# A change to a kernel

A Trainium2 kernel in Tile. Each change is traced through the code before it is run; then its result is given, and at the end why.

## The inputs

From the reference program:

~~~python
D_MODEL = 2048
BATCH = 1
SEQ = 256
DEPTH = 1
SSM_WIDTH = D_MODEL // 2
SSM_GROUP = 16
SSM_GROUPS = SSM_WIDTH // SSM_GROUP
SSM_STATE = 64
ATTN_WIDTH = D_MODEL - SSM_WIDTH
HEAD_DIM = 128
N_HEADS = ATTN_WIDTH // HEAD_DIM
DILATED_BRANCHES = ((128, 1), (512, 4), (2048, 16))
FFN_HIDDEN = ((8 * D_MODEL + 3 * 256 - 1) // (3 * 256)) * 256
IN_PROJ_WIDTH = SSM_WIDTH + 3 * ATTN_WIDTH
N_MOD = 6
DT_MIN = 1e-3
DT_MAX = 1e-1
NORM_EPS = 1e-6
MASK_VALUE = -1e30
kernel_name = "hybrid_s5_dilated_alibi_block"
_drawn_inputs = setup_inputs
def setup_inputs(seed: int = 0) -> dict:
    key = jax.random.key(seed)
    ks = jax.random.split(key, 24)
    f32 = jnp.float32
    nrm = lambda k, shape, s: jax.random.normal(k, shape, f32) * s
    D, G, N, C = D_MODEL, SSM_GROUPS, SSM_STATE, SSM_GROUP
    x = jax.random.normal(ks[0], (BATCH, SEQ, D), f32)
    c = jax.random.normal(ks[1], (BATCH, D), f32)
    w_ada = nrm(ks[2], (DEPTH, D, N_MOD * D), 0.5 * D ** -0.5)
    b_ada = nrm(ks[3], (DEPTH, N_MOD * D), 0.05)
    norm1_w = 1.0 + nrm(ks[4], (DEPTH, D), 0.02)
    w_in = nrm(ks[5], (DEPTH, D, IN_PROJ_WIDTH), D ** -0.5)
    ssm_a_re = -0.5 + nrm(ks[6], (DEPTH, G, N), 0.01)
    ssm_a_im = jnp.pi * jnp.arange(N, dtype=f32)[None, None, :] + nrm(ks[7], (DEPTH, G, N), 0.01)
    ssm_log_dt = jax.random.uniform(ks[8], (DEPTH, G), f32, math.log(DT_MIN), math.log(DT_MAX))
    ssm_b_re = nrm(ks[9], (DEPTH, G, N, C), (2 * C) ** -0.5)
    ssm_b_im = nrm(ks[10], (DEPTH, G, N, C), (2 * C) ** -0.5)
    ssm_c_re = nrm(ks[11], (DEPTH, G, C, N), (2 * N) ** -0.5)
    ssm_c_im = nrm(ks[12], (DEPTH, G, C, N), (2 * N) ** -0.5)
    ssm_d = nrm(ks[13], (DEPTH, G, C), 1.0)
    ssm_w_glu = nrm(ks[14], (DEPTH, SSM_WIDTH, SSM_WIDTH), SSM_WIDTH ** -0.5)
    q_norm_w = 1.0 + nrm(ks[15], (DEPTH, HEAD_DIM), 0.02)
    k_norm_w = 1.0 + nrm(ks[16], (DEPTH, HEAD_DIM), 0.02)
    w_out = nrm(ks[17], (DEPTH, D, D), D ** -0.5)
    norm2_w = 1.0 + nrm(ks[18], (DEPTH, D), 0.02)
    w_ffn_gate = nrm(ks[19], (DEPTH, D, FFN_HIDDEN), D ** -0.5)
    w_ffn_up = nrm(ks[20], (DEPTH, D, FFN_HIDDEN), D ** -0.5)
    w_ffn_down = nrm(ks[21], (DEPTH, FFN_HIDDEN, D), FFN_HIDDEN ** -0.5)
    return {"x": x, "c": c, "w_ada": w_ada, "b_ada": b_ada, "norm1_w": norm1_w,
            "w_in": w_in, "ssm_a_re": ssm_a_re, "ssm_a_im": ssm_a_im,
            "ssm_log_dt": ssm_log_dt, "ssm_b_re": ssm_b_re, "ssm_b_im": ssm_b_im,
            "ssm_c_re": ssm_c_re, "ssm_c_im": ssm_c_im, "ssm_d": ssm_d,
            "ssm_w_glu": ssm_w_glu, "q_norm_w": q_norm_w, "k_norm_w": k_norm_w,
            "w_out": w_out, "norm2_w": norm2_w, "w_ffn_gate": w_ffn_gate,
            "w_ffn_up": w_ffn_up, "w_ffn_down": w_ffn_down}
def setup_inputs(seed=0):
    import zlib
    import numpy as np
    out = dict(_drawn_inputs(seed))
    spreads = {}
    factors = {'norm1_w': 8.0,
     'ssm_a_re': 64.0,
     'ssm_a_im': 64.0,
     'ssm_log_dt': 64.0,
     'ssm_b_re': 64.0,
     'ssm_b_im': 64.0,
     'ssm_c_re': 64.0,
     'ssm_c_im': 64.0,
     'q_norm_w': 8.0,
     'k_norm_w': 8.0,
     'norm2_w': 8.0}
    for name, (base, spread) in spreads.items():
        noise = np.random.default_rng([zlib.crc32(name.encode()), seed]).standard_normal(out[name].shape)
        drawn = base * np.exp(spread * noise) if base else spread * noise
        out[name] = __import__('jax').numpy.asarray(drawn.astype(out[name].dtype))
    for name, factor in factors.items():
        out[name] = (out[name] * factor).astype(out[name].dtype)
    return out
~~~

## The kernel

This version passes the check below. Parts that the changes do not touch are left out, as marked.

~~~python
import math
from contextlib import ExitStack
import concourse.bass as bass
import concourse.tile as tile
from concourse import mybir
F32 = mybir.dt.float32
F32R = mybir.dt.float32r
I32 = mybir.dt.int32
AF = mybir.ActivationFunctionType
ALU = mybir.AluOpType
AX = mybir.AxisListType
PSUM = bass.MemoryType.PSUM
D = 2048
# ... lines 14 to 19 stand in the diff
               ("wq", 1), ("wk", 1), ("are", 32), ("aim", 32), ("ldt", 32), ("d", 32), ("id", 128)):
    COLS[_n] = (_w, _w + _k)
    _w += _k
NSM = _w
def body(tc, sm, tabs, bc, brow, x, wada, wg2, win, wglu, wout, wgate, wup, wdown, out):
    nc = tc.nc
    V, A, PE, G, SP = nc.vector, nc.scalar, nc.tensor, nc.gpsimd, nc.sync
    es = ExitStack()
    pool = lambda name, bufs=1, **k: es.enter_context(tc.tile_pool(name=name, bufs=bufs, **k))
    const = pool("const")
    ring = pool("ring")
    act = pool("act")
    xp = pool("xp")
    acc_p = pool("accp", space=PSUM)
    ms_p = pool("msp", space=PSUM)
# ... lines 35 to 41 stand in the diff
    ident = col("id")
    ones = const.tile([128, 128], F32, name="ones")
    V.memset(ones, 1.0)
    def rsqrt(pool_, v, n, tag):
        y = pool_.tile([128, n], F32, name="rsy" + tag)
        t = pool_.tile([128, n], F32, name="rst" + tag)
        V.tensor_scalar(out=y.bitcast(I32), in0=v.bitcast(I32), scalar1=1, scalar2=None, op0=ALU.arith_shift_right)
        V.tensor_scalar(out=y.bitcast(I32), in0=y.bitcast(I32), scalar1=-1, scalar2=0x5F3759DF, op0=ALU.mult, op1=ALU.add)
        for _ in range(4):
            V.tensor_tensor(out=t, in0=y, in1=y, op=ALU.mult)
            V.tensor_tensor(out=t, in0=t, in1=v, op=ALU.mult)
# ... lines 53 to 66 stand in the diff
    def mm_tok(ps, lhs, hl, j, first, last):
        hi, lo = hl
        for t in range(2):
            for n, (a, w) in enumerate(((0, hi), (0, lo), (1, hi))):
                PE.matmul(ps[:, t], lhsT=lhs(a, t), rhs=w[:, j], start=first and n == 0, stop=last and n == 2)
    s1 = ExitStack()
# ... lines 73 to 82 stand in the diff
    V.tensor_scalar(out=sc_t, in0=sc_t, scalar1=0.5, scalar2=0.5, op0=ALU.mult, op1=ALU.add)
    V.tensor_tensor(out=cs, in0=sc_t, in1=col("c"), op=ALU.mult)
# ... lines 85 to 119 stand in the diff
                PE.matmul(ps[32 * q:32 * q + 32], lhsT=c32[:, kc], rhs=wt[:, j], start=kc < 4, stop=kc >= 12)
            if h < 7:
                yield
        kind, b = divmod(blk, 4)
        ev = T2([128, 512], "adaev")
        A.copy(ev, ps)
        cols = slice(b * 4, b * 4 + 4)
# ... lines 127 to 133 stand in the diff
        else:
            pc = ms([128, 4], "adac")
            for j in range(4):
                PE.matmul(pc[:, j:j + 1], lhsT=ev[:, j * 128:(j + 1) * 128], rhs=ones[:, 0:1], start=True, stop=True)
            if kind in (0, 3):
                n, bn = ("sh1", "bsh1") if kind == 0 else ("sh2", "bsh2")
                V.tensor_tensor(out=gcol[n][:, cols], in0=pc, in1=col(bn)[:, cols], op=ALU.add)
            else:
                n, bn, wn = ("g1", "bsc1", "w1") if kind == 1 else ("g2", "bsc2", "w2")
                V.tensor_tensor(out=gcol[n][:, cols], in0=pc, in1=col(bn)[:, cols], op=ALU.add)
                V.scalar_tensor_tensor(out=gcol[n][:, cols], in0=gcol[n][:, cols], scalar=1.0, in1=col(wn)[:, cols],
                                       op0=ALU.add, op1=ALU.mult)
        yield
# ... lines 147 to 154 stand in the diff
        V.tensor_tensor(out=o, in0=a, in1=b, op=op)
    def ts(o, a, s1_, s2_, o0, o1=None):
        if o1 is None:
            V.tensor_scalar(out=o, in0=a, scalar1=s1_, scalar2=None, op0=o0)
        else:
            V.tensor_scalar(out=o, in0=a, scalar1=s1_, scalar2=s2_, op0=o0, op1=o1)
    dt_ = SC("dt"); ard = SC("ard"); th = SC("th"); tmpa = SC("ta"); tmpb = SC("tb"); tmpc = SC("tc"); tmpd = SC("td")
# ... lines 162 to 247 stand in the diff
                pb = pw[:, 1:4, r, pr].rearrange("p k q -> p q k").unsqueeze(3).to_broadcast([128, 4, 3, 16])
                tt(dst[:, e], pb, Bb, ALU.mult)
# ... lines 250 to 274 stand in the diff
                pb = pw[:, 1:5, r, pr].rearrange("p k q -> p q k").unsqueeze(3).to_broadcast([128, 4, 4, 16])
                tt(dst[:, e], pb, Cb, ALU.mult)
# ... lines 277 to 282 stand in the diff
        for Q in range(4):
            V.scalar_tensor_tensor(out=T[96:128, Q, 3], in0=ident[96:128, 96:128], scalar=col("d")[96:128, 4 * m + Q:4 * m + Q + 1],
                                   in1=pk[96:128, Q], op0=ALU.mult, op1=ALU.add)
        for i in range(3):
# ... lines 287 to 300 stand in the diff
                f = el[:, l, r, pr].unsqueeze(1).unsqueeze(3).to_broadcast([128, 2, 4, n])
                tt(dst[:, :, :, 0:n], E[:, :, :, 0:n], f, ALU.mult)
            tt(E[:, 0, :, n:2 * n], ea[:, 0, :, 0:n], eb[:, 1, :, 0:n], ALU.subtract)
# ... lines 304 to 313 stand in the diff
            ts(tmp[:, k], xnT[kc // 8][:, kc % 8], gcol["g1"][:, kc:kc + 1], gcol["sh1"][:, kc:kc + 1], ALU.mult, ALU.add)
# ... lines 315 to 323 stand in the diff
                        w = slice(c * 128, c * 128 + 128)
# ... lines 325 to 333 stand in the diff
            for i in range(4):
                src = uacc[b][32 * Q:32 * Q + 32].rearrange("p m (j i) -> p m i j", i=4)[:, :, i]
                (A.copy if (Q * 4 + i) % 2 else V.tensor_copy)(U[32 * i:32 * i + 32, 4 * b:4 * b + 4, Q], src)
    yT = [P8([128, 4, 2, 256], f"yT{i}", F32R) for i in range(2)]
    def ssm_batch(m):
        wv, te = wv_t[m], te_t[m]
        Vt = wv[:, 1]
        T = te[:, 0:512].rearrange("p (q r c) -> p q r c", q=4, r=4)
        E = te[:, 512:1024].rearrange("p (e q j) -> p e q j", e=2, q=4)
        S = ms([128, 2, 4, 64], "S")
# ... lines 344 to 371 stand in the diff
            for r in range(4):
                PE.matmul(yq[:, r], lhsT=T[:, Q, r], rhs=U[:, m, Q], start=r == 0, stop=False, skip_group_check=True,
                          tile_position=(0, 32 * Q))
            for r in range(4):
# ... lines 376 to 388 stand in the diff
        A.mul(dst[:, 0], yf, 0.5)
        V.scalar_tensor_tensor(out=dst[:, 1], in0=yf, scalar=0.5, in1=dst[:, 0].bitcast(F32), op0=ALU.mult, op1=ALU.subtract)
    dct = p1.tile([128, 2, 384], F32, name="dct")
# ... lines 392 to 398 stand in the diff
        psv = ps.rearrange("p t (h e) -> p t h e", h=4)
        A.activation(sq, psv, AF.Square)
        ssq = p2.tile([128, 8], F32, name="ssq", bufs=2)
# ... lines 402 to 410 stand in the diff
            tp = ms([128, 2, 256], "qtp")
            for h2 in range(2):
                for t in range(2):
# ... lines 414 to 489 stand in the diff
                    w = slice(c * 128, c * 128 + 128)
                    for n, (wt, a) in enumerate(((hl[0], 0), (hl[0], 1), (hl[1], 0))):
                        PE.matmul(z[:, c], lhsT=wt[:, j, w], rhs=yT[kc // 4][:, kc % 4, a], start=(kc == 0 and n == 0 and c % 2 == 0),
                                  stop=(kc == 7 and n == 2), skip_group_check=True)
            step()
        th_ = T4([128, 4, 256], "zth")
        A.activation(th_, z, AF.Tanh, scale=0.5)
        yy = T4([128, 4, 256], "zy")
        tt(yy, yT[nb][:, :, 0].bitcast(F32), yT[nb][:, :, 1].bitcast(F32), ALU.add)
        V.scalar_tensor_tensor(out=yy, in0=th_, scalar=1.0, in1=yy, op0=ALU.add, op1=ALU.mult)
        mt = act.tile([128, 4, 2, 256], F32R, name="mixS", tag="act", bufs=4)
        A.mul(mt[:, :, 0], yy, 0.5)
        V.scalar_tensor_tensor(out=mt[:, :, 1], in0=yy, scalar=0.5, in1=mt[:, :, 0].bitcast(F32), op0=ALU.mult, op1=ALU.subtract)
        mix.append(mt)
    x1 = [xp.tile([128, D], F32, name=f"x1{t}", tag="x", bufs=2) for t in range(2)]
# ... lines 505 to 511 stand in the diff
                mm_tok(ps, lambda a, t: src[:, kc % 4, a, t * 128:(t + 1) * 128], hl, j, kc == 0, kc == 15)
            step()
    def wout_post(ps, nb):
        ns = slice(nb * 512, nb * 512 + 512)
        for t in range(2):
            tmp = T2([128, 512], "xg")
            tt(tmp, ps[:, t], gate1["t"][:, ns], ALU.mult)
            tt(x1[t][:, ns], tmp, x1[t][:, ns], ALU.add)
            j2 = T2([128, 512], "xsq")
            A.activation(j2, x1[t][:, ns], AF.Square, accum_out=ss2[:, t, nb:nb + 1])
    ps0 = acc([128, 2, 512], "wo")
# ... lines 523 to 530 stand in the diff
    wout_part(ps0, 0, range(4, 6))
    wout_part(ps1, 1, range(4, 6))
    wout_part(ps0, 0, range(6, 8))
    wout_post(ps0, 0)
    wout_part(ps1, 1, range(6, 8))
    wout_post(ps1, 1)
    for _ in ada:
        pass
    for nb in (2, 3):
        ps = acc([128, 2, 512], "wo")
        wout_part(ps, nb, range(8))
        wout_post(ps, nb)
    sst = const.tile([128, 2], F32, name="sst")
    V.tensor_reduce(out=sst, in_=ss2, axis=AX.X, op=ALU.add)
# ... lines 545 to 547 left out
    for kg in range(4):
        xn = T4([128, 2, 512], "xn2")
# ... lines 550 to 552 left out
        for k2 in range(2):
            tp = ms([128, 2, 256], "xtp")
            for k in range(2):
                for t in range(2):
                    PE.transpose(tp[:, k, t * 128:(t + 1) * 128], xn[:, t, (k2 * 2 + k) * 128:(k2 * 2 + k + 1) * 128], ident)
            for k in range(2):
                kl = k2 * 2 + k
                kc = kg * 4 + kl
                f = T2([128, 256], "h2f")
                ts(f, tp[:, k], gcol["g2"][:, kc:kc + 1], gcol["sh2"][:, kc:kc + 1], ALU.mult, ALU.add)
                A.copy(h[:, kl, 0], f)
                tt(h[:, kl, 1], f, h[:, kl, 0].bitcast(F32), ALU.subtract)
        h2T.append(h)
    s1.close()
    s2 = ExitStack()
    f1 = s2.enter_context(tc.tile_pool(name="f1", bufs=1, reuse_waits="tile"))
# ... lines 569 to 582 stand in the diff
        for j in range(4):
            pb = ms([128, 512], "g2b")
            PE.matmul(pb, lhsT=ones, rhs=gate2[:, j * 512:(j + 1) * 512], start=True, stop=True)
            A.copy(gate2[:, j * 512:(j + 1) * 512], pb)
    for nb in range(NB_F):
        pss = []
# ... lines 589 to 595 stand in the diff
                if hf % 4 == 3 and nb >= 1:
# ... lines 597 to 606 stand in the diff
                for t in range(2):
                    PE.transpose(tp[:, k, t * 128:(t + 1) * 128], sg[:, t, (k2 * 2 + k) * 128:(k2 * 2 + k + 1) * 128], ident)
            split(at[:, 2 * k2:2 * k2 + 2], tp)
        aT.append(at)
    while g2q:
        g2step()
    g2fin()
    for nb in range(4):
# ... lines 615 to 626 stand in the diff
    s2.close()
    es.close()
def layout(inputs):
    import numpy as np
    f = lambda n: np.ascontiguousarray(inputs[n]).astype(np.float32, copy=False)
    ca = np.ascontiguousarray
    def tiles(w):
        K, N = w.shape
        return ca(w.reshape(K // 256, 2, 128, N // 512, 512).transpose(3, 0, 2, 1, 4).reshape(N // 512, K // 256, 128, 1024))
    colv = lambda v: v.reshape(-1, 128).T
    wada, bada = f("w_ada")[0], f("b_ada")[0].reshape(6, D)
    pairs = lambda a: a.reshape(32, 2, 64).transpose(1, 2, 0).reshape(128, 32)
    parts = {"c": colv(f("c")[0]), "w1": colv(f("norm1_w")[0]), "w2": colv(f("norm2_w")[0]),
# ... lines 640 to 650 left out
    bc = np.concatenate([bl(f("ssm_b_re")[0]), bl(f("ssm_b_im")[0]), cl(f("ssm_c_re")[0]), cl(f("ssm_c_im")[0])], 1)
    d = np.arange(256)[:, None] - np.arange(256)[None, :]
    mult = ((d >= 0) & (d <= 128)).astype(np.float32) + ((d >= 0) & (d % 4 == 0)) + ((d >= 0) & (d % 16 == 0))
    dist = np.where(mult > 0, -d, -1e36).astype(np.float32)
    mult = mult.astype(np.float32)
# ... lines 656 to 658 left out
    wg2 = ca(wada[:, 5 * D:].reshape(16, 128, 2, 1024).transpose(2, 0, 1, 3))
    return {"sm": sm, "tabs": ca(tabs), "bc": ca(bc), "brow": ca(bada[[2, 5]]), "x": f("x")[0].reshape(2, 128, D),
            "wada": wa, "wg2": wg2, "win": tiles(f("w_in")[0]), "wglu": tiles(f("ssm_w_glu")[0]), "wout": tiles(f("w_out")[0]),
            "wgate": tiles(f("w_ffn_gate")[0]), "wup": tiles(f("w_ffn_up")[0]), "wdown": tiles(f("w_ffn_down")[0])}
# ... lines 663 to 676 left out
~~~

## The check

Each version is built for the chip and then run in the instruction-level simulator with its race detector on. The run must end, and the outputs must be finite and agree with the reference within bounds. A version can fail by a data race, a semaphore race, a deadlock, NaN or inf, wrong values, a read of memory that it has not written, or a refusal by the build. The simulator fills memory that was never written with NaN and refuses most reads of bytes that still belong to an earlier tile. Tile gives a tile its slot at its first write; tiles of one tag take their slots in the order in which the code first writes them, while other ready work may be reordered; a deadlock over slots is found when the kernel is built.

## Change 1, to the kernel above

~~~diff
--- before.py
+++ after.py
@@ -14,6 +14,8 @@
 HID = 5632
 NB_F = HID // 512
 EPS = 1e-6
+LA = 3
+NTAB = 4
 COLS = {}
 _w = 0
 for _n, _k in (("c", 16), ("w1", 16), ("w2", 16), ("bsh1", 16), ("bsc1", 16), ("bsh2", 16), ("bsc2", 16),
@@ -35,7 +37,7 @@
     def acc(shape, name="acc"):
         return acc_p.tile(shape, F32, name=name, tag="acc", bufs=2)
     def ms(shape, name="ms"):
-        return ms_p.tile(shape, F32, name=name, tag="ms", bufs=4)
+        return ms_p.tile(shape, F32, name=name, tag="ms", bufs=3)
     smt = const.tile([128, NSM], F32, name="smt")
     A.dma_start(smt, sm)
     col = lambda n: smt[:, COLS[n][0]:COLS[n][1]]
@@ -53,14 +55,32 @@
             V.tensor_scalar(out=t, in0=t, scalar1=-0.5, scalar2=1.5, op0=ALU.mult, op1=ALU.add)
             V.tensor_tensor(out=y, in0=y, in1=t, op=ALU.mult)
         return y
-    def wsplit(src):
-        raw = ring.tile([128, 2, 512], F32, name="raw", bufs=4)
+    es.enter_context(tc.manual_schedule(engines={mybir.EngineType.SP}))
+    def load(src):
+        raw = ring.tile([128, 2, 512], F32, name="raw", bufs=6)
         SP.dma_start(raw.rearrange("p k n -> p (k n)"), src)
-        hi = ring.tile([128, 2, 512], F32R, name="whi", bufs=3)
-        lo = ring.tile([128, 2, 512], F32R, name="wlo", bufs=3)
-        A.copy(hi, raw)
-        V.tensor_tensor(out=lo, in0=raw, in1=hi.bitcast(F32), op=ALU.subtract)
-        return hi, lo
+        return raw
+    order = [win[b, kg * 2 + hf] for kg in range(4) for hf in range(2) for b in range(2)]
+    for b in range(2):
+        order += [win[blk, hf] for blk in (2 + b, 4 + b, 6 + b) for hf in range(8)]
+    order += [wglu[nb, hf] for nb in range(2) for hf in range(4)]
+    order += [wout[nb, hf] for nb, hfs in ((0, range(4)), (1, range(4)), (0, range(4, 6)), (1, range(4, 6)),
+                                           (0, range(6, 8)), (1, range(6, 8)), (2, range(8)), (3, range(8))) for hf in hfs]
+    order += [w[nb, hf] for nb in range(NB_F) for w in (wgate, wup) for hf in range(8)]
+    order += [wdown[nb, hf] for nb in range(4) for hf in range(22)]
+    order.reverse()
+    ready = []
+    def ahead(n):
+        while len(ready) < n and order:
+            raw = load(order.pop())
+            hi = ring.tile([128, 2, 512], F32R, name="whi", bufs=4)
+            lo = ring.tile([128, 2, 512], F32R, name="wlo", bufs=4)
+            A.copy(hi, raw)
+            V.tensor_tensor(out=lo, in0=raw, in1=hi.bitcast(F32), op=ALU.subtract)
+            ready.append((hi, lo))
+    def take():
+        ahead(LA)
+        return ready.pop(0)
     def split(dst, src):
         A.copy(dst[:, :, 0], src)
         V.tensor_tensor(out=dst[:, :, 1], in0=src, in1=dst[:, :, 0].bitcast(F32), op=ALU.subtract)
@@ -73,10 +93,18 @@
     sp1 = lambda name, bufs=1, **k: s1.enter_context(tc.tile_pool(name=name, bufs=bufs, **k))
     p1 = sp1("p1")
     p2 = sp1("p2")
-    P8 = lambda shape, name, dt=F32: p2.tile(shape, dt, name=name, tag="s8", bufs=7)
+    P8 = lambda shape, name, dt=F32: p2.tile(shape, dt, name=name, tag="s8", bufs=6)
     P4 = lambda shape, name, dt=F32: p2.tile(shape, dt, name=name, tag="s4", bufs=4)
     T4 = lambda shape, name: p2.tile(shape, F32, name=name, tag="t4", bufs=2)
-    T2 = lambda shape, name: p2.tile(shape, F32, name=name, tag="t2", bufs=5)
+    T2 = lambda shape, name: p2.tile(shape, F32, name=name, tag="t2", bufs=2)
+    def WK(name):
+        w = p2.tile([128, 3, 512], F32, name=name, tag="wk", bufs=2)
+        def part(i, *shape):
+            n = math.prod(shape)
+            names = "abcd"[:len(shape)]
+            v = w[:, i, 0:n]
+            return v.rearrange(f"p ({' '.join(names)}) -> p {' '.join(names)}", **dict(zip(names, shape)))
+        return part
     sc_t = p1.tile([128, 16], F32, name="sct")
     cs = const.tile([128, 16], F32, name="cs")
     A.activation(sc_t, col("c"), AF.Tanh, scale=0.5)
@@ -85,35 +113,12 @@
     c32 = p1.tile([128, 16, 32], F32, name="c32")
     V.memset(c32, 0.0)
     V.tensor_copy(c32[:, :, 0], cs)
-    xt = [xp.tile([128, D], F32, name=f"x{t}", tag="x", bufs=2) for t in range(2)]
-    for t in range(2):
-        A.dma_start(xt[t], x[t])
-    ss1 = p1.tile([128, 2], F32, name="ss1")
-    for t in range(2):
-        junk = P8([128, D], "junk")
-        A.activation(junk, xt[t], AF.Square, accum_out=ss1[:, t:t + 1])
-    V.tensor_scalar(out=ss1, in0=ss1, scalar1=1.0 / D, scalar2=EPS, op0=ALU.mult, op1=ALU.add)
-    rs1 = rsqrt(p1, ss1, 2, "a")
-    V.tensor_scalar(out=xt[0], in0=xt[0], scalar1=rs1[:, 0:1], scalar2=None, op0=ALU.mult)
-    A.mul(xt[1], xt[1], rs1[:, 1:2])
-    xnT = []
-    for h in range(2):
-        xn = P8([128, 8, 256], f"xnT{h}")
-        for q in range(4):
-            ps = ms([128, 2, 256], "tp")
-            for k in range(2):
-                kc = h * 8 + q * 2 + k
-                for t in range(2):
-                    PE.transpose(ps[:, k, t * 128:(t + 1) * 128], xt[t][:, kc * 128:(kc + 1) * 128], ident)
-            (A.copy if q % 2 else V.tensor_copy)(xn[:, 2 * q:2 * q + 2], ps)
-        xnT.append(xn)
     gcol = {n: const.tile([128, 16], F32, name=n) for n in ("g1", "sh1", "g2", "sh2")}
     gate1 = {}
     def ada_block(blk):
-        ps = ms([128, 512], "ada")
+        ps = ms_p.tile([128, 512], F32, name="ada", bufs=1)
         for h in range(8):
-            wt = p2.tile([128, 2, 512], F32, name="adaw", bufs=2)
-            SP.dma_start(wt.rearrange("p k n -> p (k n)"), wada[blk, h])
+            wt = load(wada[blk, h])
             for j in range(2):
                 kc = h * 2 + j
                 q = kc % 4
@@ -127,7 +132,7 @@
         if kind == 2:
             if b == 0:
                 gate1["t"] = P8([128, D], "gate1")
-            SP.dma_start(ev[1:2], brow[0:1, b * 512:(b + 1) * 512])
+            G.dma_start(ev[1:2], brow[0:1, b * 512:(b + 1) * 512])
             pb = ms([128, 512], "adab")
             PE.matmul(pb, lhsT=ones, rhs=ev, start=True, stop=True)
             A.copy(gate1["t"][:, b * 512:(b + 1) * 512], pb)
@@ -147,8 +152,30 @@
     def ada_stream(blks):
         for b in blks:
             yield from ada_block(b)
-    bct = P8([128, 4, 32, 16], "bct")
-    G.dma_start(bct.rearrange("p a b c -> p (a b c)"), bc)
+    ada = ada_stream([8, 9, 10, 11, 12, 13, 14, 15, 16, 17, 18, 19])
+    xt = [xp.tile([128, D], F32, name=f"x{t}", tag="x", bufs=2) for t in range(2)]
+    for t in range(2):
+        A.dma_start(xt[t], x[t])
+    xnT = []
+    def x_norm():
+        ss1 = p1.tile([128, 2], F32, name="ss1")
+        for t in range(2):
+            junk = P8([128, D], "junk")
+            A.activation(junk, xt[t], AF.Square, accum_out=ss1[:, t:t + 1])
+        V.tensor_scalar(out=ss1, in0=ss1, scalar1=1.0 / D, scalar2=EPS, op0=ALU.mult, op1=ALU.add)
+        rs1 = rsqrt(p1, ss1, 2, "a")
+        V.tensor_scalar(out=xt[0], in0=xt[0], scalar1=rs1[:, 0:1], scalar2=None, op0=ALU.mult)
+        A.mul(xt[1], xt[1], rs1[:, 1:2])
+        for h in range(2):
+            xn = P8([128, 8, 256], f"xnT{h}")
+            for q in range(4):
+                ps = ms([128, 2, 256], "tp")
+                for k in range(2):
+                    kc = h * 8 + q * 2 + k
+                    for t in range(2):
+                        PE.transpose(ps[:, k, t * 128:(t + 1) * 128], xt[t][:, kc * 128:(kc + 1) * 128], ident)
+                (A.copy if q % 2 else V.tensor_copy)(xn[:, 2 * q:2 * q + 2], ps)
+            xnT.append(xn)
     def SC(n, w=32):
         return p1.tile([128, w], F32, name="ss_" + n)
     def tt(o, a, b, op):
@@ -162,86 +189,119 @@
     pw = p1.tile([128, 5, 3, 32], F32, name="pw")
     rho4 = SC("rho4")
     el = p1.tile([128, 6, 2, 32], F32, name="el")
-    A.activation(dt_, col("ldt"), AF.Exp)
-    tt(ard, col("are"), dt_, ALU.mult)
-    tt(th, col("aim"), dt_, ALU.mult)
-    A.activation(tmpa, ard, AF.Exp)
-    A.activation(rho4, ard, AF.Exp, scale=4.0)
-    MAGIC = 12582912.0
-    C1 = 6.28125
-    C2 = 0.001934051513671875
-    C3 = 2 * math.pi - C1 - C2
-    ts(tmpb, th, 1.0 / (2 * math.pi), MAGIC, ALU.mult, ALU.add)
-    ts(tmpb, tmpb, MAGIC, None, ALU.subtract)
-    for cst in (C1, C2, C3):
-        V.scalar_tensor_tensor(out=th, in0=tmpb, scalar=-cst, in1=th, op0=ALU.mult, op1=ALU.add)
-    ts(th, th, 3.1415925, -3.1415925, ALU.min, ALU.max)
-    A.activation(tmpb, th, AF.Sin)
-    A.activation(tmpc, th, AF.Sin, scale=0.5)
-    tt(tmpc, tmpc, tmpc, ALU.mult)
-    ts(tmpc, tmpc, -2.0, 1.0, ALU.mult, ALU.add)
-    V.memset(pw[:, 0, 0], 1.0)
-    V.memset(pw[:, 0, 1], 0.0)
-    tt(pw[:, 1, 0], tmpa, tmpc, ALU.mult)
-    tt(pw[:, 1, 1], tmpa, tmpb, ALU.mult)
-    def csq(ore, oim, re, im):
-        tt(tmpd, re, im, ALU.mult)
-        tt(dt_, im, im, ALU.mult)
-        tt(ard, re, re, ALU.mult)
-        tt(ore, ard, dt_, ALU.subtract)
-        ts(oim, tmpd, 2.0, None, ALU.mult)
-    csq(pw[:, 2, 0], pw[:, 2, 1], pw[:, 1, 0], pw[:, 1, 1])
-    tt(tmpd, pw[:, 2, 0], pw[:, 1, 0], ALU.mult)
-    tt(dt_, pw[:, 2, 1], pw[:, 1, 1], ALU.mult)
-    tt(pw[:, 3, 0], tmpd, dt_, ALU.subtract)
-    tt(tmpd, pw[:, 2, 0], pw[:, 1, 1], ALU.mult)
-    tt(dt_, pw[:, 2, 1], pw[:, 1, 0], ALU.mult)
-    tt(pw[:, 3, 1], tmpd, dt_, ALU.add)
-    csq(pw[:, 4, 0], pw[:, 4, 1], pw[:, 2, 0], pw[:, 2, 1])
-    ts(pw[:, :, 2], pw[:, :, 1], -1.0, None, ALU.mult)
-    ts(bct[:, 3], bct[:, 3], -1.0, None, ALU.mult)
-    csq(th, tmpa, tmpc, tmpb)
-    csq(el[:, 0, 0], el[:, 0, 1], th, tmpa)
-    for l in range(5):
-        csq(el[:, l + 1, 0], el[:, l + 1, 1], el[:, l, 0], el[:, l, 1])
-    zr = SC("zr"); zi = SC("zi")
-    tt(tmpa, col("are"), col("are"), ALU.mult)
-    tt(tmpb, col("aim"), col("aim"), ALU.mult)
-    tt(tmpa, tmpa, tmpb, ALU.add)
-    V.reciprocal(tmpa, tmpa)
-    ts(tmpb, pw[:, 1, 0], -1.0, None, ALU.add)
-    tt(zr, tmpb, col("are"), ALU.mult)
-    tt(tmpc, pw[:, 1, 1], col("aim"), ALU.mult)
-    tt(zr, zr, tmpc, ALU.add)
-    tt(zr, zr, tmpa, ALU.mult)
-    tt(zi, pw[:, 1, 1], col("are"), ALU.mult)
-    tt(tmpc, tmpb, col("aim"), ALU.mult)
-    tt(zi, zi, tmpc, ALU.subtract)
-    tt(zi, zi, tmpa, ALU.mult)
-    b16 = lambda a: a.unsqueeze(2).to_broadcast([128, 32, 16])
-    bb0 = T4([128, 2, 32, 16], "bb0")
-    bb1 = T4([128, 2, 32, 16], "bb1")
-    for e in range(2):
-        tt(bb0[:, e], bct[:, e], b16(zr), ALU.mult)
-        tt(bb1[:, e], bct[:, e], b16(zi), ALU.mult)
-    tt(bct[:, 0], bb0[:, 0], bb1[:, 1], ALU.subtract)
-    tt(bct[:, 1], bb0[:, 1], bb1[:, 0], ALU.add)
+    bct = P8([128, 4, 32, 16], "bct")
+    def s5_consts():
+        SP.dma_start(bct.rearrange("p a b c -> p (a b c)"), bc)
+        MAGIC = 12582912.0
+        stt = lambda o, a_, sc, b_, o0, o1: V.scalar_tensor_tensor(out=o, in0=a_, scalar=sc, in1=b_, op0=o0, op1=o1)
+        def horner(o, x, cs_):
+            ts(o, x, cs_[-1], None, ALU.mult)
+            for c_ in cs_[-2:0:-1]:
+                stt(o, o, c_, x, ALU.add, ALU.mult)
+            ts(o, o, cs_[0], None, ALU.add)
+        fact = math.factorial
+        ki = p1.tile([128, 32], I32, name="ki")
+        def vexp(o, x, kf, r):
+            ts(r, x, -87.3, 88.7, ALU.max, ALU.min)
+            ts(kf, r, 1.0 / math.log(2.0), MAGIC, ALU.mult, ALU.add)
+            ts(kf, kf, MAGIC, None, ALU.subtract)
+            for cst in (0.693359375, math.log(2.0) - 0.693359375):
+                stt(r, kf, -cst, r, ALU.mult, ALU.add)
+            ts(ki, kf, 127.0, 8388608.0, ALU.add, ALU.mult)
+            horner(o, r, [1.0 / fact(n) for n in range(9)])
+            tt(o, o, ki.bitcast(F32), ALU.mult)
+            stt(o, x, -87.3, o, ALU.is_ge, ALU.mult)
+        vexp(dt_, col("ldt"), tmpa, tmpb)
+        tt(ard, col("are"), dt_, ALU.mult)
+        tt(th, col("aim"), dt_, ALU.mult)
+        vexp(tmpa, ard, tmpb, tmpc)
+        tt(rho4, tmpa, tmpa, ALU.mult)
+        tt(rho4, rho4, rho4, ALU.mult)
+        C1 = 6.28125
+        C2 = 0.001934051513671875
+        C3 = 2 * math.pi - C1 - C2
+        ts(tmpb, th, 1.0 / (2 * math.pi), MAGIC, ALU.mult, ALU.add)
+        ts(tmpb, tmpb, MAGIC, None, ALU.subtract)
+        for cst in (C1, C2, C3):
+            stt(th, tmpb, -cst, th, ALU.mult, ALU.add)
+        ts(th, th, 0.5, None, ALU.mult)
+        tt(tmpc, th, th, ALU.mult)
+        horner(tmpb, tmpc, [(-1.0) ** n / fact(2 * n + 1) for n in range(8)])
+        tt(tmpb, tmpb, th, ALU.mult)
+        horner(tmpd, tmpc, [(-1.0) ** n / fact(2 * n) for n in range(9)])
+        tt(tmpc, tmpb, tmpb, ALU.mult)
+        tt(tmpb, tmpb, tmpd, ALU.mult)
+        ts(tmpb, tmpb, 2.0, None, ALU.mult)
+        ts(tmpc, tmpc, -2.0, 1.0, ALU.mult, ALU.add)
+        V.memset(pw[:, 0, 0], 1.0)
+        V.memset(pw[:, 0, 1], 0.0)
+        tt(pw[:, 1, 0], tmpa, tmpc, ALU.mult)
+        tt(pw[:, 1, 1], tmpa, tmpb, ALU.mult)
+        def csq(ore, oim, re, im):
+            tt(tmpd, re, im, ALU.mult)
+            tt(dt_, im, im, ALU.mult)
+            tt(ard, re, re, ALU.mult)
+            tt(ore, ard, dt_, ALU.subtract)
+            ts(oim, tmpd, 2.0, None, ALU.mult)
+        csq(pw[:, 2, 0], pw[:, 2, 1], pw[:, 1, 0], pw[:, 1, 1])
+        tt(tmpd, pw[:, 2, 0], pw[:, 1, 0], ALU.mult)
+        tt(dt_, pw[:, 2, 1], pw[:, 1, 1], ALU.mult)
+        tt(pw[:, 3, 0], tmpd, dt_, ALU.subtract)
+        tt(tmpd, pw[:, 2, 0], pw[:, 1, 1], ALU.mult)
+        tt(dt_, pw[:, 2, 1], pw[:, 1, 0], ALU.mult)
+        tt(pw[:, 3, 1], tmpd, dt_, ALU.add)
+        csq(pw[:, 4, 0], pw[:, 4, 1], pw[:, 2, 0], pw[:, 2, 1])
+        ts(pw[:, :, 2], pw[:, :, 1], -1.0, None, ALU.mult)
+        ts(bct[:, 3], bct[:, 3], -1.0, None, ALU.mult)
+        csq(th, tmpa, tmpc, tmpb)
+        csq(el[:, 0, 0], el[:, 0, 1], th, tmpa)
+        for l in range(5):
+            csq(el[:, l + 1, 0], el[:, l + 1, 1], el[:, l, 0], el[:, l, 1])
+        zr = SC("zr"); zi = SC("zi")
+        tt(tmpa, col("are"), col("are"), ALU.mult)
+        tt(tmpb, col("aim"), col("aim"), ALU.mult)
+        tt(tmpa, tmpa, tmpb, ALU.add)
+        V.reciprocal(tmpa, tmpa)
+        ts(tmpb, pw[:, 1, 0], -1.0, None, ALU.add)
+        tt(zr, tmpb, col("are"), ALU.mult)
+        tt(tmpc, pw[:, 1, 1], col("aim"), ALU.mult)
+        tt(zr, zr, tmpc, ALU.add)
+        tt(zr, zr, tmpa, ALU.mult)
+        tt(zi, pw[:, 1, 1], col("are"), ALU.mult)
+        tt(tmpc, tmpb, col("aim"), ALU.mult)
+        tt(zi, zi, tmpc, ALU.subtract)
+        tt(zi, zi, tmpa, ALU.mult)
+        b16 = lambda a: a.unsqueeze(2).to_broadcast([128, 32, 16])
+        bb0 = T4([128, 2, 32, 16], "bb0")
+        bb1 = T4([128, 2, 32, 16], "bb1")
+        for e in range(2):
+            tt(bb0[:, e], bct[:, e], b16(zr), ALU.mult)
+            tt(bb1[:, e], bct[:, e], b16(zi), ALU.mult)
+        tt(bct[:, 0], bb0[:, 0], bb1[:, 1], ALU.subtract)
+        tt(bct[:, 1], bb0[:, 1], bb1[:, 0], ALU.add)
     HV = ((slice(0, 64), slice(0, 16)), (slice(64, 128), slice(16, 32)))
     wv_t, te_t = {}, {}
+    te_x = {}
+    def te_for(m):
+        if m not in (4, 5):
+            return P4([128, 1024], "te")
+        if m == 4:
+            te_x[0] = xp.tile([128, 2, 1024], F32, name="te45", tag="x", bufs=2)
+        return te_x[0][:, m - 4]
     def ssm_tables(m):
         pr = slice(4 * m, 4 * m + 4)
         Bm = bct[:, 0:2, pr]
         Cm = bct[:, 2:4, pr]
         wv = P8([128, 2, 4, 2, 4, 32], f"wv")
-        te = P4([128, 1280], "te")
+        te = te_for(m)
         wv_t[m], te_t[m] = wv, te
         wst = T4([128, 4, 2, 4, 32], "wst")
         G.memset(wst, 0.0)
         for e in range(2):
             for ps_, cs_ in HV:
                 V.tensor_copy(wst[ps_, :, e, 3, cs_], Bm[ps_, e])
-        ta = T2([128, 2, 4, 3, 16], "wta")
-        tb = T2([128, 2, 4, 3, 16], "wtb")
+        wk = WK("wkt")
+        ta, tb = wk(0, 2, 4, 3, 16), wk(1, 2, 4, 3, 16)
         for e in range(2):
             Bb = Bm[:, e].unsqueeze(2).to_broadcast([128, 4, 3, 16])
             for dst, r in ((ta, 0), (tb, 1)):
@@ -250,25 +310,26 @@
         for ps_, cs_ in HV:
             tt(wst[ps_, :, 0, 0:3, cs_], ta[ps_, 0, :, ::-1], tb[ps_, 1, :, ::-1], ALU.subtract)
             tt(wst[ps_, :, 1, 0:3, cs_], ta[ps_, 1, :, ::-1], tb[ps_, 0, :, ::-1], ALU.add)
+        yield
         for h in range(2):
             ps = ms([128, 4, 128], "wtp")
             for q2 in range(2):
                 for e in range(2):
                     PE.transpose(ps[:, q2 * 2 + e], wst[:, h * 2 + q2, e].rearrange("p i c -> p (i c)"), ident)
             A.copy(wv[:, 0, 2 * h:2 * h + 2].rearrange("p q e i c -> p (q e) (i c)"), ps)
-        c0 = T2([128, 4, 2, 32], "c0")
+        c0 = wk(2, 4, 2, 32)
         G.memset(c0, 0.0)
         for ps_, cs_ in HV:
             for e in range(2):
                 V.tensor_copy(c0[ps_, :, e, cs_], Cm[ps_, e])
+        yield
         pk = ms([128, 4, 32], "pk")
         for Q in range(4):
             for e in range(2):
                 PE.matmul(pk[:, Q], lhsT=wst[:, Q, e].rearrange("p i c -> p (i c)"), rhs=c0[:, Q, e], start=e == 0, stop=e == 1)
         Vt = wv[:, 1]
         G.memset(Vt, 0.0)
-        va = T2([128, 2, 4, 4, 16], "va")
-        vb = T2([128, 2, 4, 4, 16], "vb")
+        va, vb = wk(0, 2, 4, 4, 16), wk(1, 2, 4, 4, 16)
         for e in range(2):
             Cb = Cm[:, e].unsqueeze(2).to_broadcast([128, 4, 4, 16])
             for dst, r in ((va, 0), (vb, 2)):
@@ -277,6 +338,7 @@
         for ps_, cs_ in HV:
             tt(Vt[ps_, :, 0, :, cs_], va[ps_, 0], vb[ps_, 1], ALU.subtract)
             tt(Vt[ps_, :, 1, :, cs_], va[ps_, 1], vb[ps_, 0], ALU.add)
+        yield
         T = te[:, 0:512].rearrange("p (q r c) -> p q r c", q=4, r=4)
         G.memset(T[:, :, 0:3], 0.0)
         V.tensor_copy(T[:, :, 3], pk)
@@ -287,14 +349,11 @@
             V.tensor_copy(T[32 * i:32 * i + 32, :, 2], T[32 * i + 32:32 * i + 64, :, 3])
         V.tensor_copy(T[0:64, :, 1], T[64:128, :, 3])
         V.tensor_copy(T[0:32, :, 0], T[96:128, :, 3])
-        dec = te[:, 1024:1280].rearrange("p (q j) -> p q j", q=4)
-        G.tensor_copy(dec, rho4[:, pr].unsqueeze(2).to_broadcast([128, 4, 64]))
-        G.memset(dec[:, :, 0:1], 0.0)
+        yield
         E = te[:, 512:1024].rearrange("p (e q j) -> p e q j", e=2, q=4)
         V.memset(E[:, 0, :, 0:1], 1.0)
         V.memset(E[:, 1, :, 0:1], 0.0)
-        ea = T2([128, 2, 4, 32], "ea")
-        eb = T2([128, 2, 4, 32], "eb")
+        ea, eb = wk(0, 2, 4, 32), wk(1, 2, 4, 32)
         for l in range(6):
             n = 1 << l
             for dst, r in ((ea, 0), (eb, 1)):
@@ -304,10 +363,7 @@
             tt(E[:, 1, :, n:2 * n], ea[:, 1, :, 0:n], eb[:, 0, :, 0:n], ALU.add)
     uacc = [acc([128, 4, 256], f"uacc{i}") for i in range(2)]
     hT = []
-    tabs_done = 0
-    for kg in range(4):
-        for _ in ada_stream([kg, 4 + kg]):
-            pass
+    def make_h(kg):
         tmp = T4([128, 4, 256], "htmp")
         for k in range(4):
             kc = kg * 4 + k
@@ -315,9 +371,11 @@
         h = act.tile([128, 4, 2, 256], F32R, name="hT", tag="act", bufs=4)
         split(h, tmp)
         hT.append(h)
+    def u_units(kg):
+        h = hT[kg]
         for hf in range(2):
             for b in range(2):
-                hl = wsplit(win[b, kg * 2 + hf])
+                hl = take()
                 for j in range(2):
                     k = hf * 2 + j
                     for c in range(4):
@@ -325,9 +383,25 @@
                         for n, (wt, a) in enumerate(((hl[0], 0), (hl[0], 1), (hl[1], 0))):
                             PE.matmul(uacc[b][:, c], lhsT=wt[:, j, w], rhs=h[:, k, a], start=(kg == 0 and k == 0 and n == 0 and c % 2 == 0),
                                       stop=(kg == 3 and k == 3 and n == 2), skip_group_check=True)
-        if kg >= 1:
-            ssm_tables(tabs_done)
-            tabs_done += 1
+                        if c % 2:
+                            yield
+    def tabs_early():
+        for m in range(NTAB):
+            yield from ssm_tables(m)
+    tab_gen = tabs_early()
+    for _ in ada_stream([0, 4]):
+        pass
+    x_norm()
+    s5_consts()
+    for kg in range(4):
+        make_h(kg)
+        ahead(4)
+        a_ = ada_stream([kg + 1, kg + 5]) if kg < 3 else ada
+        u_ = u_units(kg)
+        for n, _ in enumerate(u_):
+            next(a_, None)
+            if kg >= 1 or n >= 8:
+                next(tab_gen, None)
     U = xp.tile([128, 8, 4, 64], F32, name="U", tag="x", bufs=2)
     for b in range(2):
         for Q in range(4):
@@ -344,28 +418,29 @@
         for Q in range(4):
             for e in range(2):
                 PE.matmul(S[:, e, Q], lhsT=wv[:, 0, Q, e].rearrange("p i c -> p (i c)"), rhs=U[:, m, Q], start=True, stop=True)
+        yield
         Er = E[:, 0].unsqueeze(1).to_broadcast([128, 2, 4, 64])
         Ei = E[:, 1].unsqueeze(1).to_broadcast([128, 2, 4, 64])
-        a = T2([128, 2, 4, 64], "ra")
-        b = T2([128, 2, 4, 64], "rb")
+        wk = WK("wks")
+        a, b, s = (wk(i, 2, 4, 64) for i in range(3))
         tt(a, S, Er, ALU.mult)
         tt(b, S, Ei, ALU.mult)
-        s = T2([128, 2, 4, 64], "rs")
         tt(s[:, 0], a[:, 0], b[:, 1], ALU.add)
         tt(s[:, 1], a[:, 1], b[:, 0], ALU.subtract)
-        g = T2([128, 2, 4, 64], "rg")
-        fl = lambda z: z.rearrange("p q j -> p (q j)")
+        yield
+        g, a2, b2 = a, b, s
         for e in range(2):
-            V.tensor_tensor_scan(out=fl(g[:, e]), data0=te[:, 1024:1280], data1=fl(s[:, e]), initial=0.0,
-                                 op0=ALU.mult, op1=ALU.add)
-        a2 = T2([128, 2, 4, 64], "ra2")
-        b2 = T2([128, 2, 4, 64], "rb2")
+            for Q in range(4):
+                V.tensor_tensor_scan(out=g[:, e, Q], data0=rho4[:, 4 * m + Q:4 * m + Q + 1].to_broadcast([128, 64]), data1=s[:, e, Q],
+                                     initial=0.0, op0=ALU.mult, op1=ALU.add)
         tt(a2, g, Er, ALU.mult)
         tt(b2, g, Ei, ALU.mult)
-        hp = T2([128, 2, 4, 64], "hp")
+        hp = g
         V.memset(hp[:, :, :, 0:1], 0.0)
         tt(hp[:, 0, :, 1:64], a2[:, 0, :, 0:63], b2[:, 1, :, 0:63], ALU.subtract)
         tt(hp[:, 1, :, 1:64], a2[:, 1, :, 0:63], b2[:, 0, :, 0:63], ALU.add)
+        yield
+        yield
         y = ms([128, 4, 64], "y")
         for Q in range(4):
             yq = y[32 * Q:32 * Q + 32]
@@ -376,13 +451,15 @@
                 for e in range(2):
                     PE.matmul(yq[:, r], lhsT=Vt[:, Q, e, r], rhs=hp[:, e, Q], start=False, stop=e == 1, skip_group_check=True,
                               tile_position=(0, 32 * Q))
-        ysb = T2([128, 64, 4], "ysb")
+        yield
+        ysb, t1 = wk(1, 64, 4), wk(2, 64, 4)
         A.copy(ysb, y.rearrange("p r j -> p j r"))
-        t1 = T2([128, 64, 4], "gl")
         A.activation(t1, ysb, AF.Square)
+        yield
         ts(t1, t1, 0.044715, 1.0, ALU.mult, ALU.add)
         tt(t1, t1, ysb, ALU.mult)
         A.activation(t1, t1, AF.Tanh, scale=math.sqrt(2.0 / math.pi))
+        yield
         V.scalar_tensor_tensor(out=ysb, in0=t1, scalar=1.0, in1=ysb, op0=ALU.add, op1=ALU.mult)
         dst = yT[m // 4][:, m % 4]
         yf = ysb.rearrange("p j r -> p (j r)")
@@ -392,7 +469,7 @@
     G.dma_start(dct.rearrange("p a n -> p (a n)"), tabs)
     wqs = p1.tile([128, 1], F32, name="wqs")
     ts(wqs, col("wq"), 128.0 ** -0.5, None, ALU.mult)
-    vt = xp.tile([128, 2, 2, 512], F32, name="vt", tag="x", bufs=2)
+    vt = P8([128, 2, 2, 512], "vt")
     qkT, mixA = {}, {}
     def qk_post(b, which, ps):
         sq = T4([128, 2, 4, 128], "sq")
@@ -402,9 +479,11 @@
         V.tensor_reduce(out=ssq, in_=sq.rearrange("p t h e -> p (t h) e"), axis=AX.X, op=ALU.add)
         ts(ssq, ssq, 1.0 / 128, EPS, ALU.mult, ALU.add)
         r = rsqrt(p2, ssq, 8, "q")
+        yield
         qn = T4([128, 2, 4, 128], "qn")
         tt(qn.rearrange("p t h e -> p (t h) e"), psv.rearrange("p t h e -> p (t h) e"),
            r.unsqueeze(2).to_broadcast([128, 8, 128]), ALU.mult)
+        yield
         if which == 0:
             qkT[b] = P8([128, 2, 4, 256], f"qkT")
         for hh in range(2):
@@ -414,76 +493,99 @@
                     PE.transpose(tp[:, h2, t * 128:(t + 1) * 128], qn[:, t, hh * 2 + h2], ident)
             A.activation(qkT[b][:, which, 2 * hh:2 * hh + 2], tp, AF.Copy, scale=(wqs if which == 0 else col("wk"))[:, 0:1])
     def head(b, h):
-        if h == 0:
+        if b not in mixA:
             mixA[b] = P8([128, 4, 2, 256], f"mixA", F32R)
         q, k = qkT[b][:, 0, h], qkT[b][:, 1, h]
         S = ms([128, 384], "sc")
         PE.matmul(S[:, 0:128], lhsT=q[:, 0:128], rhs=k[:, 0:128], start=True, stop=True)
         PE.matmul(S[:, 128:384], lhsT=q[:, 128:256], rhs=k, start=True, stop=True)
-        sb = T2([128, 384], "asb")
+        yield
+        if b == 1 and h % 2:
+            wk = WK("wkh")
+            sb, e = wk(0, 384), wk(1, 384)
+        else:
+            hd = p2.tile([128, 2, 384], F32, name="hd", bufs=1)
+            sb, e = hd[:, 0], hd[:, 1]
         V.scalar_tensor_tensor(out=sb, in0=dct[:, 0], scalar=2.0 ** -(4 * b + h + 1), in1=S, op0=ALU.mult, op1=ALU.add)
         st = p2.tile([128, 4], F32, name="ast", bufs=3)
         parts = (slice(0, 128), slice(128, 384))
         for t in range(2):
             V.tensor_reduce(out=st[:, t:t + 1], in_=sb[:, parts[t]], axis=AX.X, op=ALU.max)
         ts(st[:, 0:2], st[:, 0:2], -1.0, None, ALU.mult)
-        e = T2([128, 384], "ae")
+        yield
         for t in range(2):
             A.activation(e[:, parts[t]], sb[:, parts[t]], AF.Exp, bias=st[:, t:t + 1])
+        yield
         for t in range(2):
             V.scalar_tensor_tensor(out=sb[:, parts[t]], in0=e[:, parts[t]], scalar=1.0, in1=dct[:, 1, parts[t]], op0=ALU.mult,
                                    op1=ALU.mult, accum_out=st[:, 2 + t:3 + t])
         V.reciprocal(st[:, 2:4], st[:, 2:4])
         for t in range(2):
             A.mul(e[:, parts[t]], sb[:, parts[t]], st[:, 2 + t:3 + t])
+        yield
         tp = ms([128, 384], "ptp")
         PE.transpose(tp[:, 0:128], e[:, 0:128], ident)
         PE.transpose(tp[:, 128:256], e[:, 128:256], ident)
         PE.transpose(tp[:, 256:384], e[:, 256:384], ident)
-        pT = T2([128, 384], "apT")
+        pT = sb
         A.copy(pT, tp)
+        yield
         o = ms([128, 256], "ao")
         hs = slice(h * 128, h * 128 + 128)
         PE.matmul(o, lhsT=vt[:, b, 0, hs], rhs=pT[:, 0:256], start=True, stop=False)
         PE.matmul(o[:, 128:256], lhsT=vt[:, b, 1, hs], rhs=pT[:, 256:384], start=False, stop=True)
+        yield
         A.copy(mixA[b][:, h, 0], o)
         V.tensor_tensor(out=mixA[b][:, h, 1], in0=o, in1=mixA[b][:, h, 0].bitcast(F32), op=ALU.subtract)
-    ada = ada_stream([8, 9, 10, 11, 12, 13, 14, 15, 16, 17, 18, 19])
-    bgq = []
+    lanes = [[], [], [], []]
+    def advance():
+        for ln in lanes:
+            while ln:
+                try:
+                    next(ln[0])
+                    break
+                except StopIteration:
+                    ln.pop(0)
+    def flush(which):
+        while any(lanes[i] for i in which):
+            for i in which:
+                while lanes[i]:
+                    try:
+                        next(lanes[i][0])
+                        break
+                    except StopIteration:
+                        lanes[i].pop(0)
     def step():
         next(ada, None)
-        if bgq:
-            bgq.pop(0)()
-    from functools import partial
+        advance()
+    for _ in tab_gen:
+        pass
     for m in range(8):
-        if m >= tabs_done:
-            bgq.append(partial(ssm_tables, m))
-        else:
-            bgq.append(lambda: None)
-        bgq += [lambda: None, partial(ssm_batch, m), lambda: None]
+        if m >= NTAB:
+            lanes[m % 2].append(ssm_tables(m))
+        lanes[m % 2].append(ssm_batch(m))
     for b in range(2):
         for which, blk in ((0, 2 + b), (1, 4 + b), (2, 6 + b)):
             ps = acc([128, 2, 512], "qkv")
             for hf in range(8):
-                hl = wsplit(win[blk, hf])
+                hl = take()
                 for j in range(2):
                     kc = hf * 2 + j
                     mm_tok(ps, lambda a, t: hT[kc // 4][:, kc % 4, a, t * 128:(t + 1) * 128], hl, j, kc == 0, kc == 15)
                 step()
             if which < 2:
-                qk_post(b, which, ps)
+                lanes[2].append(qk_post(b, which, ps))
             else:
+                flush([2, 3])
                 A.copy(vt[:, b], ps)
                 for h in range(4):
-                    bgq.append(partial(head, b, h))
-                    bgq.append(lambda: None)
+                    lanes[2 + h % 2 * b].append(head(b, h))
     mix = []
-    while len(bgq) > 8:
-        bgq.pop(0)()
+    flush([0, 1])
     for nb in range(2):
         z = acc([128, 4, 256], "z")
         for hf in range(4):
-            hl = wsplit(wglu[nb, hf])
+            hl = take()
             for j in range(2):
                 kc = hf * 2 + j
                 for c in range(4):
@@ -505,7 +607,7 @@
     ss2 = const.tile([128, 2, 4], F32, name="ss2")
     def wout_part(ps, nb, hfs):
         for hf in hfs:
-            hl = wsplit(wout[nb, hf])
+            hl = take()
             for j in range(2):
                 kc = hf * 2 + j
                 src = mix[kc // 4]
@@ -523,8 +625,7 @@
     wout_part(ps0, 0, range(0, 4))
     ps1 = acc([128, 2, 512], "wo")
     wout_part(ps1, 1, range(0, 4))
-    while bgq:
-        bgq.pop(0)()
+    flush([2, 3])
     mix += [mixA[0], mixA[1]]
     for t in range(2):
         G.dma_start(x1[t], x[t])
@@ -569,14 +670,13 @@
     aT = []
     gate2 = f1.tile([128, D], F32, name="gate2")
     V.memset(gate2, 0.0)
-    SP.dma_start(gate2[0:1], brow[1:2])
+    G.dma_start(gate2[0:1], brow[1:2])
     g2q = [(b, k) for b in range(2) for k in range(16)]
     def g2step():
         if not g2q:
             return
         b, k = g2q.pop(0)
-        wt = f1.tile([128, 1024], F32, name="g2w", bufs=2)
-        SP.dma_start(wt, wg2[b, k])
+        wt = load(wg2[b, k]).rearrange("p k n -> p (k n)")
         g = gate2[:, b * 1024:(b + 1) * 1024]
         V.scalar_tensor_tensor(out=g, in0=wt, scalar=cs[:, k:k + 1], in1=g, op0=ALU.mult, op1=ALU.add)
     def g2fin():
@@ -589,7 +689,7 @@
         for wsrc in (wgate, wup):
             ps = acc([128, 2, 512], "ff")
             for hf in range(8):
-                hl = wsplit(wsrc[nb, hf])
+                hl = take()
                 for j in range(2):
                     kc = hf * 2 + j
                     mm_tok(ps, lambda a, t: h2T[kc // 4][:, kc % 4, a, t * 128:(t + 1) * 128], hl, j, kc == 0, kc == 15)
@@ -597,10 +697,13 @@
                     g2step()
             pss.append(ps)
             if len(pss) == 1:
-                sg = f1.tile([128, 2, 512], F32, name="sg", bufs=2)
+                sg = f1.tile([128, 2, 512], F32, name="sg", tag="sg", bufs=2)
                 A.activation(sg, ps, AF.Silu)
         tt(sg, sg, pss[1], ALU.mult)
-        at = f1.tile([128, 4, 2, 256], F32R, name="aT", tag="aT", bufs=NB_F)
+        if nb < NB_F - 1:
+            at = f1.tile([128, 4, 2, 256], F32R, name="aT", tag="aT", bufs=NB_F - 1)
+        else:
+            at = act.tile([128, 4, 2, 256], F32R, name="aT", tag="act", bufs=4)
         for k2 in range(2):
             tp = ms([128, 2, 256], "atp")
             for k in range(2):
@@ -615,12 +718,12 @@
         ps = acc([128, 2, 512], "dn")
         ns = slice(nb * 512, nb * 512 + 512)
         for hf in range(22):
-            hl = wsplit(wdown[nb, hf])
+            hl = take()
             for j in range(2):
                 kc = hf * 2 + j
                 mm_tok(ps, lambda a, t: aT[kc // 4][:, kc % 4, a, t * 128:(t + 1) * 128], hl, j, kc == 0, kc == 43)
         for t in range(2):
-            o = f1.tile([128, 512], F32, name="o", bufs=2)
+            o = f1.tile([128, 512], F32, name="o", tag="sg", bufs=2)
             tt(o, ps[:, t], gate2[:, ns], ALU.mult)
             tt(o, o, x1[t][:, ns], ALU.add)
             A.dma_start(out[t, :, ns], o)
~~~

### Trace

1. Hunks in order.
- Constants LA=3, NTAB=4.
- `ms` PSUM tag goes from 4 to 3 buffers; ada gets its own one-buffer PSUM tile.
- SP goes under manual schedule. Raw ring becomes 6, whi/wlo 4 each, with a preordered `order` list and `ahead`/`take`.
- Tag `s8` goes from 7 to 6 buffers, `t2` from 5 to 2; new tag `wk` (2 buffers, three parts of 512).
- x normalisation moves into `x_norm`; ada weights use the raw ring.
- S5 constants use polynomials in place of Exp/Sin; `bct` is loaded on SP.
- te shrinks to 1024, with te4/te5 in one `x`-tag tile; the scan reads rho4 broadcast.
- Tables, batches, qk_post and heads become generators on four lanes; `vt` moves from `xp` to `s8`.
- Out-projection, FFN and down loops use `take()`; the last aT goes to tag `act`; `o` shares tag `sg`.

2. Is the weight order right? The u phase takes (kg, hf, b) and `order` starts with `for kg ... for hf ... for b`. QKV takes blocks 2+b, 4+b, 6+b, eight each. wglu is 2×4. wout follows (0,0-3),(1,0-3),(0,4-5),(1,4-5),(0,6-7),(1,6-7), then 2 and 3, as the code calls `wout_part`. The FFN alternates gate and up; down is 4×22. Each hl is popped in the order consumed, so the sequence agrees.

3. Does the polynomial hold for the scaled inputs? ssm_log_dt × 64 lies in about [-442, -147]. r clamps to -87.3, kf = -126, ki = 2^23, a finite product, and `stt(o, x, -87.3, o, ALU.is_ge, ALU.mult)` multiplies by 0, so dt = 0, as float32 underflow gives. Then ard and th are zero, and the second vexp has kf = 0, ki = 127·2^23, result 1. The half angle gives sin 0, cos 1. Values stay finite.

4. Do the early generators line up? `u_units` yields 2·2·2·2 = 16 times per kg; an ada block yields 8 times, so two blocks fit in 16 and `make_h(kg+1)` finds g1/sh1 written. `ssm_tables` yields 4 times; kg 0 gives 8 calls and kg 1 the rest of m = 0..3.

5. Tag `s8` has 6 slots. First writes so far: junk0, junk1, xnT0, xnT1, bct, wv0 fill six. wv1 and wv2 take the junk slots; wv3 (14th table call, kg 1) takes xnT0 after `make_h(1)`. gate1 is written at ada block 8 in kg 3 and takes xnT1 after `make_h(3)`. Live: bct, wv0..wv3, gate1. gate1 is read only by `wout_post`.

6. Lane timing, with a = the count of `advance()` calls. `ssm_batch` has 7 yields, so its last chunk runs at the eighth call, together with the next generator's first chunk. Lane 0:
- batch0 a=1..8 (y matmuls a=5, yT0 write a=8)
- batch2 a=8..15
- tables4 a=15..19 (wv4 a=16)
- batch4 a=19..26 (y a=23, yT1 write a=26, since `yT[m // 4]`)
- tables6 from a=26 (wv6 a=27)
- batch6 from a=30.

Lane 1 is the same for odd m, directly after lane 0 in each advance.

7. Lane 2: `qk_post(0,0)` is appended after a=8 and writes qkT0 at a=11; `qk_post(0,1)` runs a=17..19. After a=24, `A.copy(vt[:, b], ps)` first writes vt. All four heads of b=0 go to `lanes[2 + h % 2 * b]` = lane 2. A head has 6 yields, so head 0 starts at a=25, head 1 at 31, head 2 at 37, head 3 at 43. mixA0 is first written at a=31.

8. Continue the `s8` slots. yT0 takes wv0's slot, free after batch0's y matmuls. qkT0 takes wv1's; wv4 and wv5 take wv2's and wv3's. vt takes wv4's, because batch4's y precedes it at a=23. yT1 takes wv5's. Live now: bct, gate1, yT0, qkT0, vt, yT1: six of six. Next in tag order come wv6 and wv7 at a=27.

9. Can wv6 get a slot? bct is last read by the va/vb products of tables 7 (Cm). Those write only wk parts; ta/tb and c0 likewise need wk, and wst needs `t4`. None needs wv6 or wv7, so ready Vector and GpSimd work can run ahead of the blocked `A.copy(wv...)`, and bct is released. wv6 takes it. A stall at wv6 is therefore not forced.

10. Can wv7 get one? The six holders are then gate1, yT0, yT1, vt, qkT0, wv6. Their releases:
- gate1 needs `wout_post`.
- yT0 and yT1 need the z phase.
- vt needs the b=1 heads.
- qkT0 needs the S matmuls of head(0,3), a=43.
- wv6 needs batch6's y matmuls, a=34.

11. Does any of these run before wv7? Look at `ms`, 3 buffers, first written in code order. At a=27: two wtp for tables 6, two wtp for tables 7. The tables-6 pair drains into wv6. The tables-7 pair cannot drain, because `A.copy(wv[:, 0, ...], ps)` has no destination; it holds two slots. The third slot passes pk6, pk7 and head 0's ptp, which need te and hd only. Next, a=30: S6 is matmulled from wv6 and drained into wks6. Then S7, lane 1 of the same advance: `lhsT=wv[:, 0, Q, e]` reads wv7, which is not written.

12. So S7's first write waits for wv7. After S7 in `ms` order stand head 0's ao (a=30), the sc tiles of heads 1..3 (a=31, 37, 43) and y6 (a=34). None may be first written before S7. Hence neither qkT0 nor wv6 is released, and wv7 waits on them: wv7 → slot → (y6 or head(0,3) scores) → `ms` order → S7 → wv7. The cycle closes whatever order ready work takes.

13. Could the timing differ enough to escape? Another holder would have to come after wv7; vt is written after a=24, yT1 at a=26, wv7 at a=27, and every advance in this phase comes from the one `step()` per hf. The yields of both generators are all in the diff. The margin stands.

14. Remaining places. v1's accumulator at a=41 needs q1's readers, which come later in code (behind the heads) but use `t4` and are hoistable. te45 takes an xt slot after the transposes, and lane 0 creates it before lane 1 uses it. The last aT takes an `act` slot that mix frees by then. The rho4 scans restart per Q with initial 0. No earlier fault appears.

15. Weighing: the slot cycle over `s8` (six buffers, vt added) with `ms` at three is certain on every schedule and is found at build time, before any value is computed. The forecast is a deadlock.

Verdict before the run: it deadlocks (chance of passing: 14 in 100).

### Result

The version deadlocked.

~~~text
DeadlockException: Deadlock detected!
Tile x11_4448 (needed by I-4673, InstDMACopy from kernel.py::631) is waiting for a slot of tag 'x' of pool 'xp' (bufs=2); all of that tag's slots are held by U_1632, x10_4447.
Tile wv_3054 (needed by I-3184, InstMemset from kernel.py::331) is waiting for a slot of tag 's8' of pool 'p2' (bufs=6); all of that tag's slots are held by gate1_1528, qkT_2173, vt_1671, wv_3034, yT0_1665, yT1_1666.
Tile adaev_3983 (needed by I-3984, InstTensorCopy from kernel.py::130) is waiting for a slot of tag 't2' of pool 'p2' (bufs=2); all of that tag's slots are held by adaev_3401, adaev_3761.
Tile ada_4107 (needed by I-4110, InstMatmult from kernel.py::125) is waiting for a slot of tag 'ada' (without tag= or offset=, a tile's tag is its name) of pool 'msp' (bufs=1); all of that tag's slots are held by ada_3793.
Tile raw_4340 (needed by I-4341, InstDMACopy from kernel.py::61) is waiting for a slot of tag 'raw' (without tag= or offset=, a tile's tag is its name) of pool 'ring' (bufs=6); all of that tag's slots are held by raw_4108, raw_4149, raw_4195, raw_4233, raw_4286, raw_4330.
If the tiles on a line above must be live at the same time, raise bufs= for their tag or give some of them another tag.
  line 777, in kernel: nc = program(arrays)
  line 771, in program: with tile.TileContext(nc) as tc:
~~~

## Trying a fix

Steps 10 to 12 found this cycle. `wv_3054`, needed by I-3184, is wv7; the six `s8` holders are step 10's, with `wv_3034` as wv6. `gate1_1528` sits there long before `wout_post` reads it, so its `ada` blocks can run last instead.

~~~diff
--- before.py
+++ after.py
@@ -153,5 +153,5 @@
         for b in blks:
             yield from ada_block(b)
-    ada = ada_stream([8, 9, 10, 11, 12, 13, 14, 15, 16, 17, 18, 19])
+    ada = ada_stream([12, 13, 14, 15, 16, 17, 18, 19, 8, 9, 10, 11])
     xt = [xp.tile([128, D], F32, name=f"x{t}", tag="x", bufs=2) for t in range(2)]
     for t in range(2):
~~~

Blocks 12 to 19 use the 16 calls of kg 3 and 48 QKV steps; gate1 is first written at the eighth z step. Then wv6 takes wv5's slot and wv7 takes bct's; mixA0 waits only for y6. Blocks 8 and 9 end at calls 72 and 80, before their `wout_post`. No space is added to a nearly full SBUF. The risks are gate1 waiting for yT0 while its `adab` tile holds an `ms` slot, and a later fault so far hidden. Chance of passing: 77 in 100.

The patched version passed the check.

The run confirms that writing `gate1` last lets wv7 through and that step 14's remaining places bring no second fault in the check; the patched version was not run on a chip. The patch cures the fault and gives up only `gate1`'s early readiness. One correction: "mixA0 waits only for y6" is too narrow, since any release of an `s8` slot serves, wv7's by y7 too. No left-out line was needed for the cause or the patch.

## Why change 1 failed

The deciding rule is given with the check: tiles of one tag are first written in code order, so a tile queued in `ms` cannot pass one whose input is missing. Before the change, `bgq` ran each late table whole and then its batch before the next table, `vt` lay in `xp`, and `s8` had seven buffers.

On a chip. The build stops while the instructions are being ordered, so no program exists and nothing reaches a chip.

The trace in hindsight. The trace's forecast was right. Steps 8 and 10 to 12 decided it, and they hold: six holders, then the loop through `ms` order. The message bears out step 9, since `bct` is no longer a holder and `wv_3034`, wv6, is. The recount agrees: seven yields per batch, four per table, six per head. Step 14 called the readers before v1's accumulator "hoistable" without proof; the patched version passed with that order unchanged. Its claim that `mix` frees a slot for the last `aT` rests on left-out lines: `h2T` likely takes the same tag, and then the slot comes from `h2T`, not from `mix`.

To carry over. When a tag loses a buffer, gains a long-lived tile or has its work reordered, list the tag's live tiles at each first write, then check whether every release depends, through data or through some tag's code order, on the tile that waits for the slot. A holder that is written long before its first reader is a good one to move.
